# A change to a kernel

A Trainium2 kernel in raw Bass. Each change is traced through the code before it is run; then its result is given, and at the end why.

## The inputs

From the reference program:

~~~python
D_MODEL = 1024
BATCH = 1
SEQ = 512
DEPTH = 2
N_EVEN = (DEPTH + 1) // 2
N_ODD = DEPTH // 2
GDN_HEAD_DIM = 128
GDN_WIDTH = D_MODEL // 2
GDN_HEADS = GDN_WIDTH // GDN_HEAD_DIM
CONV_K = 4
CHUNK = 64
S5_WIDTH = D_MODEL - GDN_WIDTH
S5_GROUP = 16
S5_GROUPS = S5_WIDTH // S5_GROUP
S5_STATE = 64
SB_HEAD_DIM = 128
SB_HEADS = D_MODEL // SB_HEAD_DIM
QBLOCK = 128
FFN_HIDDEN = -(-8 * D_MODEL // (3 * 256)) * 256
EVEN_IN = 4 * GDN_WIDTH + 2 * GDN_HEADS + S5_WIDTH
NORM_EPS = 1e-6
kernel_name = "hybrid_gdn_s5_stickbreak_adaln"
~~~

The reference program's inputs, by name, type and shape:

~~~text
x: float32 [1, 512, 1024]
c: float32 [1, 1024]
ada_w: float32 [2, 1024, 6144]
ada_b: float32 [2, 6144]
norm_mix_w: float32 [2, 1024]
norm_ffn_w: float32 [2, 1024]
ffn_w_in: float32 [2, 1024, 5632]
ffn_w_out: float32 [2, 2816, 1024]
hy_w_in: float32 [1, 1024, 2568]
hy_conv_w: float32 [1, 4, 1536]
hy_a_log: float32 [1, 4]
hy_dt_bias: float32 [1, 4]
hy_head_norm_w: float32 [1, 128]
s5_lam_re: float32 [1, 32, 64]
s5_lam_im: float32 [1, 32, 64]
s5_log_dt: float32 [1, 32]
s5_b_re: float32 [1, 32, 64, 16]
s5_b_im: float32 [1, 32, 64, 16]
s5_c_re: float32 [1, 32, 16, 64]
s5_c_im: float32 [1, 32, 16, 64]
s5_d: float32 [1, 512]
s5_glu_w: float32 [1, 512, 512]
s5_glu_b: float32 [1, 512]
hy_w_out: float32 [1, 1024, 1024]
sb_w_in: float32 [1, 1024, 3072]
sb_w_out: float32 [1, 1024, 1024]
final_norm_w: float32 [1024]
~~~

## The kernel

This version passes the check below. Parts that the changes do not touch are left out, as marked.

~~~python
from contextlib import ExitStack
import numpy as np
import concourse.bass as bass
from concourse import mybir
F32 = mybir.dt.float32
F32R = mybir.dt.float32r
I32 = mybir.dt.int32
ALU = mybir.AluOpType
ACT = mybir.ActivationFunctionType
AX = mybir.AxisListType
P = 128
T = 512
D = 1024
KT = D // P
# ... lines 15 to 17 left out
NH = 4
# ... lines 19 to 26 left out
B_U, B_QKV, B_Z, B_GLU, B_OUT0, B_FF0 = 0, 4, 16, 20, 24, 32
FF_UNITS = 2 * (HALVES[0] + HALVES[1]) + 2 * 16
B_SB = B_FF0 + FF_UNITS
# ... lines 30 to 50 left out
def trunk(nc, x, c, ada_w, ada_b, norm_mix_w, norm_ffn_w, ffn_w_in, ffn_w_out, hy_w_in, hy_conv_w,
# ... lines 52 to 55 left out
    with ctx:
        base = -(-nc.sbuf_base // 64) * 64
        def at(name, offset, shape, dt=F32):
            return nc.alloc_sbuf_tensor_at(name, shape, dt, offset=base + round(offset * KB))
# ... lines 60 to 63 left out
        hn_hi = at("hn_hi", 64, [P, KT, T], F32R)
        hn_lo = at("hn_lo", 80, [P, KT, T], F32R)
        ff_hi = at("ff_hi", 96, [P, 12, T], F32R)
        ff_lo = at("ff_lo", 120, [P, 12, T], F32R)
        ada1_in = [at(f"ada1_in{s}", 144 + 12 * s, [P, 3072]) for s in range(2)]
        ada1_acc = at("ada1_acc", 168, [P, 3072])
# ... lines 70 to 86 left out
        m_pair, u_pair = (t[:, :, :].rearrange("p (i two) m -> p i two m", two=2) for t in (m_in, u_rows))
# ... lines 88 to 94 left out
        pw_re, pw_im = (at(n, 176.25 + 0.5625 * i, [P, SC + 1, PAIRS])
                        for i, n in enumerate(("pw_re", "pw_im")))
        f_co = at("f_co", 177.375, [P, 2, PAIRS])
        y_s5 = at("y_s5", 162, [P, 4, SC, NC])
# ... lines 99 to 104 stand in the diff
            return at(name, offset, [P, NH, TT, P])
        cq, ck, cv = (conv[:, w_, :, :].rearrange("p h (c i) -> p h c i", c=TT) for w_ in range(3))
# ... lines 107 to 122 left out
        out_tok = at("out_tok", 64, [P, TT, D])
# ... lines 124 to 128 left out
        ident, ones, triu, tril, below = (small(n, [P, P])
# ... lines 130 to 166 left out
        CONV, NMIX, NFFN, NFIN, GLUB, HNW = 0, 48, 64, 80, 88, 92
        banks = ctx.enter_context(nc.psum_tensor("banks", [P, 8, T], F32))
        bank = [banks[:, i, :] for i in range(8)]
# ... lines 170 to 172 left out
        def sem(name):
            return ctx.enter_context(nc.semaphore(name))
        raw_in = [sem(f"raw{s}_loaded") for s in range(2)]
        hi_done, lo_done = sem("weights_hi_done"), sem("weights_lo_done")
        block_done, block_free = sem("block_done"), sem("block_free")
# ... lines 178 to 183 left out
        xn_tok, xn_t, xn_done = sem("x_normed"), sem("x_normed_turned"), sem("x_normed_copied")
        ada0_ld = [sem(f"ada0_loaded{s}") for s in range(2)]
# ... lines 186 to 191 stand in the diff
        sq_done, sq_added, ss_done = sem("squares_ready"), sem("squares_added"), sem("mean_square_ready")
        sd_done, diag_done, rb_done = sem("norm_root_ready"), sem("norm_diag_ready"), sem("norm_rows_ready")
# ... lines 194 to 210 left out
        g_done, gc_sum, gc_diff, gates = (sem(n) for n in (
# ... lines 212 to 223 left out
        o_done, o_sq_done, o_root, on_done, mo_hi_done, mo_done = (sem(n) for n in (
# ... lines 225 to 262 left out
        def _(sp):
            def load_slot(n, s, views, first=False):
                if not first:
                    sp.wait_ge(lo_done, n - 1)
                for dst, src in views:
                    sp.dma_start(dst, src).then_inc(raw_in[s], 16)
            def cols(wt, col, k=KT, width=256):
                def views(s):
                    half = k // 2
                    dst = raw[s][:, 0:k * width].rearrange("p (k m) -> p k m", k=k)
                    src = wt[:, bass.ds(col, width)].rearrange("(k p) m -> p k m", p=P)
                    return [(dst[:, 0:half, :], src[:, 0:half, :]), (dst[:, half:k, :], src[:, half:k, :])]
                return views
            def ada0_tile(part, t):
                n = 8 * part + t
                if n >= 18:
                    sp.wait_ge(ada_used, n - 1)
                src = ada_w[0].rearrange("(p t) n -> p t n", t=8)[:, t, part * D:(part + 1) * D]
                sp.dma_start(ada0_in[n % 2][:, :], src).then_inc(ada0_ld[n % 2], 16)
            x_rows = x[0].rearrange("(t p) d -> p t d", p=P)
            for t in range(TT):
                sp.dma_start(x_tok[:, t, :], x_rows[:, t, :]).then_inc(x_in, 16)
            w = hy_w_in[0]
            U0 = 4 * W + 2 * NH
            for g in range(8):
                rows = ada_w[0].rearrange("(p t) n -> p t n", t=8)[:, 2 * (g % 4):2 * (g % 4) + 2, :]
                sp.dma_start(ada_first[g // 2][:, 2 * (g % 2):2 * (g % 2) + 2, :],
                             rows[:, :, (g // 4) * D:(g // 4 + 1) * D]).then_inc(first_ld[g], 16)
# ... lines 291 to 295 left out
            sp.wait_ge(hn_done, KT)
            sp.dma_start(skip[:, :, :].rearrange("p g h -> p (g h)"), s5_d.to_broadcast([GH, W]))\
              .then_inc(skip_in, 16)
            for t in range(4):
                sp.wait_ge(block_free, B_U + t + 1)
# ... lines 301 to 303 left out
            sp.wait_ge(u_out, 64)
# ... lines 305 to 307 left out
            for n in range(5, 8):
                load_slot(n, n % 2, cols(w, 256 * (n - 2))(n % 2))
            sp.wait_ge(v_done, 1)
            for t in range(8):
                ada0_tile(2, t)
                if t % 4 == 3:
                    load_slot(8 + t // 4, t // 4, cols(w, 256 * (6 + t // 4))(t // 4))
            for t in range(2):
                ada0_tile(3, t)
            for t in range(2, 7):
                ada0_tile(3, t)
            sp.wait_ge(k_done, 8)
            sp.wait_ge(skip_done, 1)
            for j in range(1, SC):
                sp.dma_start(m_in[j * GH:(j + 1) * GH, :, j * GH:P],
                             m_in[0:GH, :, 0:P - j * GH]).then_inc(m_done, 16)
            ada0_tile(3, 7)
            for s in range(2):
# ... lines 326 to 350 stand in the diff
                    def in_slots(i):
                        for s in range(2):
                            sp.wait_ge(lo_done, slot + 2 * i + s - 1)
                            dst = raw[s][:, :].rearrange("p (k two m) -> p k two m", k=KT, two=2)
                            for two in range(2):
                                src = ffn_w_in[layer][:, bass.ds(two * F + (first + s) * P + i * 256, P)]
                                sp.dma_start(dst[:, :, two, :], src.rearrange("(k p) m -> p k m", p=P))\
                                  .then_inc(raw_in[s], 16)
                    with sp.Fori(0, n_f // 2) as i:
                        in_slots(i)
                    slot += n_f
                    rows = ffn_w_out[layer][first * P:(first + n_f) * P, :]
                    with sp.Fori(0, 2) as i:
                        for s in range(4):
                            load_slot(slot + 4 * i + s, s % 2,
                                      cols(rows, 512 * i + 128 * s, k=n_f, width=P)(s % 2))
                    slot += 8
                    first += n_f
            ffn(0, 16)
            with sp.Fori(0, 2) as i:
                for pair in range(2):
                    for kind in range(3):
                        s = (3 * pair + kind) % 2
                        load_slot(54 + 6 * i + 3 * pair + kind, s,
                                  cols(sb_w_in[0], kind * D + 256 * pair + 512 * i)(s))
            early, late = sb_w_out[0][0:6 * P, :], sb_w_out[0][6 * P:8 * P, :]
            with sp.Fori(0, 2) as i:
                for s in range(2):
                    load_slot(66 + 2 * i + s, s, cols(early, 512 * i + 256 * s, k=6)(s))
            for s in range(2):
                load_slot(70 + s, s, cols(late, 512 * s, k=2, width=512)(s))
            ffn(1, 72)
            for t in range(TT):
                if t < 3:
                    sp.wait_ge(tok_dve, t + 1)
                else:
                    sp.wait_ge(tok_act, 1)
                sp.dma_start(out[0].rearrange("(t p) d -> p t d", p=P)[:, t, :],
                             out_tok[:, t, :]).then_inc(out_sem, 16)
            sp.wait_ge(out_sem, 16 * TT)
        @block.tensor
        def _(pe):
            def pass3(o, lh, ll, rh, rl, first, last):
# ... lines 394 to 400 stand in the diff
                for k in range(k_tiles):
                    if last_tile is not None and k == k_tiles - 1:
# ... lines 403 to 408 stand in the diff
            def four_blocks(slot, unit, rhs_hi, rhs_lo, k_tiles=KT, first=False):
                for s in range(2):
                    slot_ready(slot + s)
                    for j in range(2):
                        r = 2 * s + j
# ... lines 414 to 420 stand in the diff
                        pe.wait_ge(block_free, unit + two - 3)
                mh, ml = halves_of(whi[0]), halves_of(wlo[0])
                for k in range(KT):
                    pe.wait_ge(hn_done, 8 * n + k + 1)
                    for two in range(2):
                        last = pass3(bank[pair[two]][:, :], mh[:, k, two, :], ml[:, k, two, :], hn_hi[:, k, :],
# ... lines 427 to 439 stand in the diff
                for c_ in range(TT):
                    pe.matmul(bank[6][:, c_:c_ + 1], sq_sum[:, c_ * P:(c_ + 1) * P],
                              ones[:, 0:1], start=False, stop=False)
                pe.wait_ge(sq_done, 8 * n)
                for c_ in range(TT):
                    last = pe.matmul(bank[6][:, c_:c_ + 1], last_sq[:, c_ * P:(c_ + 1) * P],
                                     ones[:, 0:1], start=False, stop=c_ == TT - 1)
# ... lines 447 to 460 stand in the diff
                    for k in range(KT):
                        m = 8 * (part + n) + k
                        last = pe.matmul(bank[b][:, m:m + 1], acc[:, k * P:(k + 1) * P], ones[:, 0:1],
                                         start=True, stop=True)
                last.then_inc(mod_sum, 1)
# ... lines 466 to 470 left out
            def shift_tile(t):
                pe.wait_ge(first_ld[t // 2], 16)
                if t == 0:
                    pe.wait_ge(c_ready, 1)
                    pe.wait_ge(sq_zero, 1)
                    pe.matmul(bank[4][:, 0:KT], ones[:, :], sq_sum[:, 0:KT], start=True, stop=False)
# ... lines 477 to 506 left out
            pe.wait_ge(ada_used, 8)
# ... lines 508 to 538 left out
            def w_turned(first, n):
                pe.wait_ge(wt_done, 2)
                pe.wait_ge(ba_copied, 1)
                for q in range(first, first + n):
# ... lines 543 to 546 left out
                        pe.wait_ge(w_done, q - 2)
                    for r in range(4):
                        i = 4 * (q % 4) + r
# ... lines 550 to 562 stand in the diff
            pe.wait_ge(w_done, 8)
            pe.wait_ge(g_abs, 1)
            pe.wait_ge(u_in, 16 * SC)
            for part in range(2):
                for hb in range(2):
                    b = 4 + 2 * part + hb
                    for r in range(8):
                        for par in range(2):
                            i = 8 * hb + r
                            last = pe.matmul(bank[b][64 * par:64 * par + 64, r * NC:(r + 1) * NC],
                                             w_in[2 * part + hb][:, r, 64 * par:64 * par + 64],
                                             u_rows[:, 2 * i + par, :], start=True, stop=True)
                    last.then_inc(p_sum, 1)
            def squares_summed(w_, heads):
                for hd in heads:
                    pe.wait_ge(qk_sq, NH * w_ + hd + 1)
                    for c_ in range(TT):
                        last = pe.matmul(bank[6 - w_][:, TT * hd + c_:TT * hd + c_ + 1],
                                         tmp_o[hd % 2][:, c_ * P:(c_ + 1) * P], ones[:, 0:1],
                                         start=True, stop=True)
                    last.then_inc(qk_sum, 1)
            def taps():
# ... lines 585 to 589 left out
                pe.wait_ge(block_free, B_QKV + 6)
                for r in range(4):
                    for q, b in enumerate(TAP_BANKS):
                        pe.matmul(bank[b][0:48, r * P:(r + 1) * P], both_re[:, 4 * q + r, :],
                                  v_re[:, 4 * q + r, 0:SC, :], start=True, stop=False)
                    for q, b in enumerate(TAP_BANKS):
# ... lines 596 to 599 left out
            def gate_sums():
# ... lines 601 to 604 left out
                pe.matmul(bank[7][:, 356:372], ones[:, :], gl, start=True, stop=True).then_inc(gc_sum, 1)
            def after_third():
                squares_summed(1, (0, 1))
                gate_sums()
            blocks_then(4, B_QKV + 4, {2: lambda: squares_summed(0, (0, 1))})
# ... lines 610 to 620 stand in the diff
                    pe.wait_ge(drained[q % 4], q // 4)
                for c_ in range(n):
# ... lines 623 to 630 left out
            pe.wait_ge(mod_done, 2)
# ... lines 632 to 675 left out
                mul("d2t", hd, Da, DaT)
            for hd in range(NH):
# ... lines 678 to 683 stand in the diff
                mul("d4t", hd, Db, DbT)
            for hd in range(NH):
                wait_drained(pe, "d4t", hd)
                wait_drained(pe, "x1", hd)
                mul("x2", hd, DaT, X)
# ... lines 689 to 696 stand in the diff
                mul("x3", hd, DbT, X)
            pe.wait_ge(ys_done, 1)
            pe.wait_ge(mod_done, 3)
            four_blocks(10, B_GLU, ys_hi, ys_lo, k_tiles=4)
# ... lines 701 to 732 left out
            for c_ in range(TT):
                for hd in range(NH):
                    if c_ == 0:
# ... lines 736 to 740 left out
                        pe.wait_ge(block_free, B_OUT0)
# ... lines 742 to 747 left out
                for hd in range(NH):
# ... lines 749 to 752 left out
                    if c_ == TT - 1:
                        last.then_inc(o_done, 1)
# ... lines 755 to 770 left out
            for r in range(4):
                if r == 2:
# ... lines 773 to 777 left out
                    slot_ready(13)
# ... lines 779 to 783 left out
            for r in range(4, 8):
                if r % 2 == 0:
                    slot_ready(12 + r // 2)
                mixed(r, s5_half + gdn_half).then_inc(block_done, 1)
            norm(1)
            def to_tokens(k):
                pe.wait_ge(h_scaled, 8 * 4 + k + 1)
                if k >= 2:
                    pe.wait_ge(fin_copied, k - 1)
                for t in range(TT):
# ... lines 794 to 802 stand in the diff
                            pe.wait_ge(block_free, unit + 4 * i + r - 3)
                            mh = whi[s][:, :].rearrange("p (k two m) -> p k two m", k=KT, two=2)
                            ml = wlo[s][:, :].rearrange("p (k two m) -> p k two m", k=KT, two=2)
# ... lines 806 to 816 stand in the diff
                    else:
                        with pe.Fori(0, n_f // 2) as i:
# ... lines 819 to 827 stand in the diff
                            slot_ready(slot + m)
                            pe.wait_ge(block_free, unit + 2 * m - 3)
                            gemm(s, s % 2, 0, ff_hi, ff_lo, n_f, P, units=2,
                                 last_tile=unit if m == 0 else None)
# ... lines 832 to 838 stand in the diff
                            gemm(s, s % 2, 0, ff_hi, ff_lo, n_f, P, units=2,
# ... lines 840 to 846 stand in the diff
                s, unit = (p_ + kind) % 2, B_SB + 6 * p_ + m
                if j == 0:
                    slot_ready(54 + 3 * p_ + kind)
                pe.wait_ge(block_free, unit - 1)
                mh = whi[s][:, :].rearrange("p (k m) -> p k m", k=KT)
                ml = wlo[s][:, :].rearrange("p (k m) -> p k m", k=KT)
                if kind < 2:
                    for k in range(KT):
                        last = pass3(bank[7 - j][:, :], mh[:, k, j * P:(j + 1) * P],
                                     ml[:, k, j * P:(j + 1) * P], hn_hi[:, k, :], hn_lo[:, k, :],
                                     k == 0, k == KT - 1)
                else:
                    for tt in range(2):
                        t0 = (2 * j + tt) * P
                        for k in range(KT):
                            last = pass3(bank[7 - j][:, tt * 256:(tt + 1) * 256],
                                         hn_hi[:, k, t0:t0 + P], hn_lo[:, k, t0:t0 + P],
# ... lines 864 to 867 left out
            def scores(hd):
                if hd % 2 == 0:
                    pe.wait_ge(block_free, B_SB + 3 * hd + 6)
# ... lines 871 to 903 left out
            def first_heads(m, ks=range(6)):
# ... lines 905 to 907 left out
                if 0 in ks:
                    pe.wait_ge(block_free, B_OUT1 + m - 1)
                mh = whi[s][:, 0:1536].rearrange("p (k m) -> p k m", k=6)
                ml = wlo[s][:, 0:1536].rearrange("p (k m) -> p k m", k=6)
                for k in ks:
                    last = pass3(bank[7 - j][:, :], mh[:, k, j * P:(j + 1) * P],
                                 ml[:, k, j * P:(j + 1) * P], ff_hi[:, k, :], ff_lo[:, k, :],
# ... lines 915 to 917 left out
            def last_heads(m):
                s = m // 4
                if m % 4 == 0:
                    slot_ready(70 + s)
# ... lines 922 to 924 left out
                for k in range(2):
                    last = pass3(bank[b][:, :], mh[:, k, c_], ml[:, k, c_], ff_hi[:, 6 + k, :],
                                 ff_lo[:, 6 + k, :], m < 6 and k == 0, k == 1)
                if m % 2 == 0:
# ... lines 929 to 936 stand in the diff
                a, b = 2 * p_, 2 * p_ + 1
                project(p_ + 1, 0)
# ... lines 939 to 982 left out
        def _(act):
# ... lines 984 to 1030 left out
            act.activation(rstd[:, :], ss[:, :], ACT.Sqrt, bias=EPS_C, scale=1.0 / D).then_inc(sd_done, 1)
# ... lines 1032 to 1048 left out
            def hi(n, s, width=2048, first=False):
# ... lines 1050 to 1052 left out
                act.activation(whi[s][:, 0:width], raw[s][:, 0:width], ACT.Copy).then_inc(hi_done, 1)
            def hi_at(n0, i, per, s, width=2048):
                act.wait_ge(raw_in[s], 32 * (n0 // 2 + 1) + 16 * per * i)
                act.wait_ge(block_done, 2 * (n0 - 1) + 2 * per * i)
                act.activation(whi[s][:, 0:width], raw[s][:, 0:width], ACT.Copy).then_inc(hi_done, 1)
# ... lines 1058 to 1064 left out
            def norm(n, shift):
                norm_root(n)
                norm_hi(n, shift)
            def square(value, n, m, i=None):
                at_ = m if i is None else m + 4 * i
                act.wait_ge(block_free, value)
# ... lines 1071 to 1081 left out
            for r in range(4):
                act.wait_ge(block_done, B_U + r + 1)
                act.activation(u_perm[:, r, :, :], perm(bank[r]), ACT.Copy).then_inc(block_free, 1)
# ... lines 1085 to 1088 left out
            def squares(n):
                hd, w_ = n % NH, n // NH
# ... lines 1091 to 1093 left out
                act.activation(tmp_o[hd % 2][:, :], conv[:, w_, hd, :], ACT.Square).then_inc(qk_sq, 1)
            def qkv(i):
# ... lines 1096 to 1101 left out
                def silu(r):
                    act.wait_ge(block_free, B_QKV + 4 * i + r + 1)
# ... lines 1104 to 1152 left out
            act.wait_ge(gc_diff, 1)
# ... lines 1154 to 1177 left out
            for r in range(4):
                act.wait_ge(block_done, B_Z + 4)
                act.activation(z_act[:, r, :], bank[r], ACT.Silu).then_inc(block_free, 1)
# ... lines 1181 to 1198 left out
            for r in range(4):
# ... lines 1200 to 1202 left out
                act.activation(tmp[r % 2][:, :], bank[r], ACT.Sigmoid,
                               bias=vb[:, GLUB + r:GLUB + r + 1]).then_inc(block_free, 1)
# ... lines 1205 to 1214 left out
            for hd in range(NH):
                act.wait_ge(o_done, hd + 1)
# ... lines 1217 to 1231 left out
            def ffn(layer, slot, unit, n):
                act.preload_act_table(ACT.Silu)
                hidden = FT * layer
                for half, n_f in enumerate(HALVES):
                    with act.Fori(0, n_f // 2) as i:
                        for s in range(2):
                            m = hidden + 2 * i + s
                            act.wait_ge(block_done, unit + 4 * i + 2 * s + 1)
# ... lines 1240 to 1244 left out
                    slot, unit, hidden = slot + n_f, unit + 2 * n_f, hidden + n_f
# ... lines 1246 to 1262 left out
                    slot, unit = slot + 8, unit + 16
# ... lines 1264 to 1269 left out
            def projected(p_, m):
# ... lines 1271 to 1273 left out
                if kind < 2:
                    act.activation(sb_qk[:, kind, n + j, :], bank[b], ACT.Copy,
                                   scale=float(P) ** -0.5 if kind == 0 else 1.0).then_inc(block_free, 1)
                else:
                    act.activation(sb_v[:, 2 * j:2 * j + 2, n:n + 2, :],
                                   bank[7 - j].rearrange("p (t h d) -> p t h d", t=2, h=2), ACT.Copy)\
                       .then_inc(block_free, 1)
# ... lines 1281 to 1301 left out
            def out_hi(hd):
                act.wait_ge(sb_o, hd + 1)
                act.activation(ff_hi[:, hd, :], bank[hd % 2], ACT.Copy).then_inc(sbo_hi, 1)
# ... lines 1305 to 1344 left out
            for m in range(KT):
                if m < 2:
                    act.wait_ge(out_added, m + 1)
                else:
                    act.wait_ge(block_free, B_OUT1 + 6 + m - 1)
# ... lines 1350 to 1358 left out
            act.activation(rstd[:, :], ss[:, :], ACT.Sqrt, bias=EPS_C, scale=1.0 / D).then_inc(sd_done, 1)
# ... lines 1360 to 1362 left out
        def _(dve):
# ... lines 1364 to 1401 left out
            def ada0_tile(part, t):
                n = 8 * part + t
                acc = ada0_acc[part % 2]
                if n == 6:
                    dve.wait_ge(c_ready, 1)
                if t == 0 and part % 2 == 0 and part > 0:
                    dve.wait_ge(mod_sum, part // 2)
# ... lines 1409 to 1414 stand in the diff
                if t == 0 or n == 6:
                    TS(acc[:, :], src, c_act[:, t:t + 1], None, MUL).then_inc(ada_used, 7 if n == 6 else 1)
                else:
                    dve.wait_ge(ada_used, n)
                    STT(acc[:, :], src, c_act[:, t:t + 1], acc[:, :], MUL, ADD)\
                        .then_inc(ada_used, 1)
# ... lines 1421 to 1427 stand in the diff
                TTO(sq_sum[:, :], sq_sum[:, :], sq[:, :], ADD).then_inc(sq_added, 1)
            def lo(n, s, width=2048):
                dve.wait_ge(hi_done, n + 1)
                TTO(wlo[s][:, 0:width], raw[s][:, 0:width], whi[s][:, 0:width].bitcast(F32), SUB)\
                    .then_inc(lo_done, 1)
            def lo_half(n, half):
                dve.wait_ge(hi_done, n + 1)
                s, c_ = n % 2, slice(1024 * half, 1024 * half + 1024)
                return TTO(wlo[s][:, c_], raw[s][:, c_], whi[s][:, c_].bitcast(F32), SUB)
            def norm_diag(n):
                dve.wait_ge(sd_done, n + 1)
                step(dve.reciprocal(rstd[:, :], rstd[:, :]))
# ... lines 1440 to 1446 stand in the diff
                    lo_half(slot, 0)
                dve.wait_ge(rb_done, n)
                def scaled(k):
# ... lines 1450 to 1453 left out
                def rest(k):
                    dve.wait_ge(hi_norm, 8 * n + k + 1)
                    STT(hn_lo[:, k, :], tmp[k % 2][:, :], mod[:, shift + k:shift + k + 1],
                        hn_hi[:, k, :].bitcast(F32), ADD, SUB).then_inc(hn_done, 1)
# ... lines 1458 to 1463 left out
                if slot is not None:
                    lo_half(slot, 1).then_inc(lo_done, 1)
            def norm(n, scale_w, shift, slot=None):
                norm_diag(n)
                norm_apply(n, scale_w, shift, slot)
# ... lines 1469 to 1531 left out
            dve.wait_ge(mod_sum, 1)
            TTO(mod[:, 0:8], bank[4][:, 0:KT], ada_bias[:, 0:8], ADD)
            TTO(mod[:, 8:16], bank[7][:, 8:16], ada_bias[:, 8:16], ADD).then_inc(mod_done, 1)
            dve.wait_ge(mod_done, 1)
            step(STT(n_scale[:, :], mod[:, 8:16], 1.0, vb[:, NMIX:NMIX + 8], ADD, MUL))
            dve.wait_ge(xn_done, KT)
            for k in range(KT):
# ... lines 1539 to 1544 left out
                TTO(hn_lo[:, k, :], tmp[k % 2][:, :], hn_hi[:, k, :].bitcast(F32), SUB).then_inc(hn_done, 1)
# ... lines 1546 to 1582 left out
            def conv_block(i, r):
                dve.wait_ge(conv_tap, 4 * i + r + 1)
                for s in range(1, 4):
                    w_ = CONV + 12 * (3 - s) + 4 * i + r
# ... lines 1587 to 1590 left out
                last.then_inc(block_free, 1)
# ... lines 1592 to 1643 left out
            for r in range(1, 4):
                for t in range(2):
                    ada0_tile(3, 2 * (r - 1) + t)
# ... lines 1647 to 1649 left out
            dve.tensor_copy(s_fac[:, :, :], bank[7][:, 356:372].rearrange("p (c n) -> p c n", c=TT))
            TTO(k_fac[:, :, :], bank[7][:, 356:372].rearrange("p (c n) -> p c n", c=TT), gc[:, :, :], SUB)\
# ... lines 1652 to 1658 stand in the diff
            step(TS(k_root[:, :, :].rearrange("p h c -> p (h c)"), bank[5][:, 0:16], EPS, None, ADD))
            step(dve.reciprocal(k_gain[:, :, :], k_root[:, :, :]))
# ... lines 1661 to 1666 stand in the diff
                q, b, _ = gp(name, hd)
                dve.wait_ge(gdn_done, q + 1)
# ... lines 1669 to 1679 left out
            for t in range(2, 4):
                ada0_tile(4, t)
# ... lines 1682 to 1692 left out
            for t in range(4, 6):
                ada0_tile(4, t)
# ... lines 1695 to 1699 left out
            for t in range(6, 8):
                ada0_tile(4, t)
# ... lines 1702 to 1709 left out
                    .then_inc(x0_done, 1)
            def onto(name, dst, op):
# ... lines 1712 to 1731 stand in the diff
            onto("x3", X, ADD)
            for r in range(4):
                dve.wait_ge(block_free, B_GLU + r + 1)
# ... lines 1735 to 1791 left out
            def residual(value, b, gate, m, units=1):
                dve.wait_ge(block_done, value)
                STT(h[:, m, :], bank[b], mod[:, bass.ds(gate + m, 1)], h[:, m, :], MUL, ADD)\
                    .then_inc(block_free, units)
            def residual_blocks(unit, slot, n, gate, banks_of):
                for m in range(KT):
                    residual(unit + m + 1, banks_of[m], gate, m)
                    if m < KT - 1:
# ... lines 1800 to 1805 stand in the diff
                hidden = FT * layer
# ... lines 1807 to 1813 stand in the diff
                            m = hidden + 2 * i + s
                            dve.wait_ge(block_done, unit + 4 * i + 2 * s + 2)
                            dve.wait_ge(gate_act, m + 1)
                            dve.wait_ge(block_free, unit + 4 * i + 2 * s)
# ... lines 1818 to 1820 left out
                            TTO(ff_lo[:, 2 * i + s, :], tmp[1][:, :], ff_hi[:, 2 * i + s, :].bitcast(F32), SUB)\
                                .then_inc(block_free, 2)
                            if with_ada:
                                dve.wait_ge(ada1_ld[s], 64 * half + 16 * i)
                                dve.wait_ge(ada_used, 46 + 8 * half + s + 2 * i)
                                STT(ada1_acc[:, :], ada1_in[s][:, :], c_act[:, bass.ds(i * 2 + (s - 2), 1)],
                                    ada1_acc[:, :], MUL, ADD).then_inc(ada_used, 1)
# ... lines 1828 to 1834 stand in the diff
                            for s in range(4):
                                residual(unit + 8 * i + 2 * s + 2, s, gate, 4 * i + s, units=2)
                                lo(slot + 2 + s + 4 * i, s % 2, n_f * P if s < 2 else 2048)
                    else:
                        for m in range(KT):
                            residual(unit + 2 * m + 2, m % 4, gate, m, units=2)
                            if final:
                                if m >= 2:
                                    dve.wait_ge(fin_t, m - 1)
                                dve.wait_ge(block_free, unit + 2 * m + 2)
# ... lines 1845 to 1848 left out
                            if m < 6 or (layer == 0 and m == 6):
                                lo(slot + 2 + m, m % 2, n_f * P if m < 6 else 2048)
# ... lines 1851 to 1857 stand in the diff
                    dve.wait_ge(sb_lo, hd)
                STT(e_b[:, :], zb[hd % 2][:, :], -1.0, zb[hd % 2][:, :], MUL, MIN).then_inc(sb_abs, 1)
                if between is not None:
                    between()
# ... lines 1862 to 1871 left out
            def out_lo(hd):
                dve.wait_ge(sbo_hi, hd + 1)
                TTO(ff_lo[:, hd, :], bank[hd % 2], ff_hi[:, hd, :].bitcast(F32), SUB).then_inc(sbo_done, 1)
# ... lines 1875 to 1919 left out
            for m in range(KT):
# ... lines 1921 to 1929 left out
                else:
                    last.then_inc(block_free, 1)
# ... lines 1932 to 1947 left out
        def _(pool):
# ... lines 1949 to 1988 left out
            for part, src in enumerate((s5_c_re, s5_c_im)):
                rows = src[0].rearrange("(q g) h p -> (g h) q p", q=4)
                for two in range(2):
                    pool.dma_start(c_raw[:, part, :, 64 * two:64 * two + 64], rows).then_inc(c_raw_in, 16)
# ... lines 1993 to 2061 left out
            for hd in range(NH):
                pool.wait_ge(qd_done, hd + 1)
                wait_drained(pool, "kt", hd)
                pool.tensor_tensor(kd_tok[:, hd, :, :], k_tok[:, hd, :, :], bc(k_fac[:, :, hd], P), MUL)\
                    .then_inc(kd_done, 1)
# ... lines 2067 to 2072 stand in the diff
                        pool.wait_ge(ada_used, 45 + 8 * half + s + 2 * i)
                        pool.wait_ge(block_done, B_FF0)
                        src = ada_w[1].rearrange("(p t) n -> p (t n)", t=8)[
                            :, bass.ds(i * (2 * 6 * D) + (s - 2) * 6 * D + half * 3 * D, 3 * D)]
                        pool.dma_start(ada1_in[s][:, :], src).then_inc(ada1_ld[s], 16)
_INS = ["x", "c", "ada_w", "ada_b", "norm_mix_w", "norm_ffn_w", "ffn_w_in", "ffn_w_out", "hy_w_in",
        "hy_conv_w", "hy_a_log", "hy_dt_bias", "hy_head_norm_w", "s5_lam_re", "s5_lam_im",
        "s5_log_dt", "s5_b_re", "s5_b_im", "s5_c_re", "s5_c_im", "s5_d", "s5_glu_w", "s5_glu_b",
        "hy_w_out", "sb_w_in", "sb_w_out", "final_norm_w"]
# ... lines 2082 to 2095 left out
~~~

## The check

Each version is built for the chip and then run in the instruction-level simulator with its race detector on. The run must end, and the outputs must be finite and agree with the reference within bounds. A version can fail by a data race, a semaphore race, a deadlock, NaN or inf, wrong values, a read of memory that it has not written, or a refusal by the build. The simulator fills memory that was never written with NaN and refuses most reads of bytes that still belong to an earlier tile.

## Change 1, to the kernel above

~~~diff
--- before.py
+++ after.py
@@ -99,6 +99,8 @@
         ys_hi, ys_lo = at("ys_hi", 154, [P, 4, T], F32R), at("ys_lo", 182, [P, 4, T], F32R)
         ada0_in = [at(f"ada0_in{s}", 178 + 4 * s, [P, 1024]) for s in range(2)]
         ada0_acc = [at("ada0_acc0", 186, [P, 1024]), at("ada0_acc1", 194.5, [P, 1024])]
+        gate_in = [at(f"gate_in{s}", o, [P, 4, D]) for s, o in enumerate((96, 138))]
+        gate_acc = at("gate_acc", 112, [P, 1024])
         conv = at("conv", 96, [P, 3, NH, T])
         z_act = at("z_act", 170, [P, NH, T])
         def gdn(name, offset):
@@ -186,6 +188,7 @@
         first_ld = [sem(f"ada_first{g}_loaded") for g in range(8)]
         ba_rows, ba_copied = sem("ba_rows_summed"), sem("ba_rows_copied")
         ada1_ld = [sem(f"ada1_loaded{s}") for s in range(2)]
+        gate_ld = [sem(f"ada_gate{s}_loaded") for s in range(2)]
         both_done = sem("both_groups_ready")
         sq_zero, shift_sum = sem("square_sums_zeroed"), sem("shift_columns_summed")
         ada_used, mod_sum, mod_done = sem("ada_tiles_used"), sem("mod_summed"), sem("mod_ready")
@@ -326,25 +329,24 @@
                 load_slot(10 + s, s, cols(s5_glu_w[0], 256 * s, k=4)(s))
             for t in range(8):
                 ada0_tile(4, t)
-            for t in range(2):
-                ada0_tile(5, t)
             for i in range(SC):
                 if i == 0:
                     for q in range(4):
                         wait_drained(sp, "y", q)
                 sp.dma_start(y_dram[i].rearrange("(g h) c -> h g c", h=GH),
                              u_rows[i * GH:(i + 1) * GH, :, :]).then_inc(y_out, 16)
-            for t in range(2, 4):
-                ada0_tile(5, t)
             sp.wait_ge(y_out, 128)
             for t in range(4):
                 sp.dma_start(y_s5[:, t, :, :],
                              y_dram[:, t * P:(t + 1) * P, :].rearrange("i p c -> p i c")).then_inc(y_in, 16)
-            for t in range(4, 8):
-                ada0_tile(5, t)
-            with sp.Fori(0, 2) as i:
-                for s in range(2):
-                    load_slot(12 + 2 * i + s, s, cols(hy_w_out[0], 512 * i + 256 * s)(s))
+            for s in range(2):
+                load_slot(12 + s, s, cols(hy_w_out[0], 256 * s)(s))
+            sp.wait_ge(o_done, NH)
+            for s in range(2):
+                sp.dma_start(gate_in[s][:, :, :], ada_w[0].rearrange("(p t) n -> p t n", t=8)[
+                    :, 4 * s:4 * s + 4, 5 * D:6 * D]).then_inc(gate_ld[s], 16)
+            for s in range(2):
+                load_slot(14 + s, s, cols(hy_w_out[0], 512 + 256 * s)(s))
             def ffn(layer, slot):
                 first = 0
                 for half, n_f in enumerate(HALVES):
@@ -394,7 +396,10 @@
                 pe.matmul(o, lh, rh, start=first, stop=False)
                 pe.matmul(o, lh, rl, start=False, stop=False)
                 return pe.matmul(o, ll, rh, start=False, stop=last)
-            def gemm(b, s, j, rhs_hi, rhs_lo, k_tiles=KT, width=256, units=1, last_tile=None):
+            def mod_column(b, part, k, acc):
+                return pe.matmul(bank[b][:, 8 * part + k:8 * part + k + 1], acc[:, k * P:(k + 1) * P],
+                                 ones[:, 0:1], start=True, stop=True)
+            def gemm(b, s, j, rhs_hi, rhs_lo, k_tiles=KT, width=256, units=1, last_tile=None, between=None):
                 mh = whi[s][:, 0:k_tiles * width].rearrange("p (k m) -> p k m", k=k_tiles)
                 ml = wlo[s][:, 0:k_tiles * width].rearrange("p (k m) -> p k m", k=k_tiles)
                 c0, c1 = j * P, (j + 1) * P
@@ -403,6 +408,8 @@
                         pe.wait_ge(block_free, last_tile)
                     last = pass3(bank[b][:, :], mh[:, k, c0:c1], ml[:, k, c0:c1],
                                  rhs_hi[:, k, :], rhs_lo[:, k, :], k == 0, k == k_tiles - 1)
+                    if between is not None and k < k_tiles - 1:
+                        between(k)
                 last.then_inc(block_done, units)
             def slot_ready(n):
                 pe.wait_ge(lo_done, n + 1)
@@ -414,7 +421,7 @@
                         if not first:
                             pe.wait_ge(block_free, unit + r - 3)
                         gemm(r, s, j, rhs_hi, rhs_lo, k_tiles)
-            def as_tiles_come(slot, unit, n, pair, halves_of):
+            def as_tiles_come(slot, unit, n, pair, halves_of, between=None):
                 slot_ready(slot)
                 if unit > 0:
                     for two in range(2):
@@ -427,13 +434,9 @@
                                      hn_lo[:, k, :], k == 0, k == KT - 1)
                         if k == KT - 1:
                             last.then_inc(block_done, 1)
+                    if between is not None and k < KT - 1:
+                        between(k)
             def norm(n, mods=()):
-                def mod_columns(part):
-                    for k in range(KT):
-                        last = pe.matmul(bank[3][:, 8 * part + k:8 * part + k + 1],
-                                         ada1_acc[:, (part % 3) * D + k * P:(part % 3) * D + (k + 1) * P],
-                                         ones[:, 0:1], start=True, stop=True)
-                    return last
                 last_sq = sq_two[1] if n == 3 else sq
                 pe.wait_ge(sq_added, 8 * n + 7)
                 pe.matmul(bank[6][:, 0:TT], ones[:, :], bd_lower[:, 15:15 + 16 * TT:16], start=True, stop=False)
@@ -447,14 +450,12 @@
                 last.then_inc(ss_done, 1)
                 if mods:
                     pe.wait_ge(ada_used, 64)
-                    mod_columns(mods[0])
+                for part in mods:
+                    for k in range(KT):
+                        mod_column(3, part, k, ada1_acc[:, (part % 3) * D:(part % 3 + 1) * D])
                 pe.wait_ge(diag_done, n + 1)
                 pe.matmul(bank[6][:, :], ones[:, :], diag[:, :, :].rearrange("p c i -> p (c i)"),
                           start=True, stop=True).then_inc(rb_done, 1)
-                for part in mods[1:]:
-                    last = mod_columns(part)
-                if mods:
-                    last.then_inc(mod_sum, 1)
             def mod_parts(part, accs, n_used, b=7):
                 for n, acc in enumerate(accs):
                     pe.wait_ge(ada_used, n_used[n])
@@ -550,13 +551,13 @@
                         last = pe.transpose(bank[W_BANKS[q % 3]][:, r * P:(r + 1) * P],
                                             src[:, i, :, :].rearrange("p j h -> p (j h)"), ident[:, :])
                     last.then_inc(wt_t_done, 1)
-            def blocks_then(slot, unit, then):
+            def blocks_then(slot, unit, then, inside=None):
                 for s in range(2):
                     slot_ready(slot + s)
                     for j in range(2):
                         r = 2 * s + j
                         pe.wait_ge(block_free, unit + r - 3)
-                        gemm(r, s, j, hn_hi, hn_lo)
+                        gemm(r, s, j, hn_hi, hn_lo, between=inside if r == 3 else None)
                         if r in then:
                             then[r]()
             blocks_then(2, B_QKV, {0: lambda: w_turned(0, 3), 1: after_second, 2: lambda: w_turned(6, 2)})
@@ -610,11 +611,17 @@
             taps()
             pe.wait_ge(k_done, 2)
             blocks_then(6, B_QKV + 8, {0: lambda: squares_summed(0, (2, 3)), 2: after_third})
-            def third_and_fourth_parts():
-                pe.wait_ge(gc_diff, 1)
-                mod_parts(2, ada0_acc, (24, 32))
-            blocks_then(8, B_Z, {0: lambda: squares_summed(1, (2, 3)),
-                                 2: third_and_fourth_parts})
+            def third_and_fourth_parts(k):
+                if 1 <= k < 5:
+                    half, part = (k - 1) % 2, 2 + (k - 1) // 2
+                    if half == 0:
+                        pe.wait_ge(gc_diff, 1)
+                        pe.wait_ge(ada_used, 8 * part + 8)
+                    for m in range(4 * half, 4 * half + 4):
+                        last = mod_column(7, part, m, ada0_acc[part % 2])
+                    if k == 4:
+                        last.then_inc(mod_sum, 1)
+            blocks_then(8, B_Z, {0: lambda: squares_summed(1, (2, 3))}, third_and_fourth_parts)
             def product(name, hd, f, n=TT):
                 q, b, _ = gp(name, hd)
                 if q >= 4:
@@ -678,6 +685,12 @@
                 wait_drained(pe, "d2t", hd)
                 pe.wait_ge(x0_done, hd + 1)
                 mul("x1", hd, DbT, X)
+                if hd == 0:
+                    pe.wait_ge(block_free, B_Z + 4)
+                    pe.wait_ge(ada_used, 40)
+                for k in range(2 * hd, 2 * hd + 2):
+                    last = mod_column(3, 4, k, ada0_acc[0])
+            last.then_inc(mod_sum, 1)
             for hd in range(NH):
                 wait_drained(pe, "d2", hd)
                 mul("d4", hd, DbT, Db)
@@ -689,8 +702,6 @@
             for hd in range(NH):
                 wait_drained(pe, "d4", hd)
                 mul("d8t", hd, Da, DaT)
-            pe.wait_ge(block_free, B_Z + 4)
-            mod_parts(4, ada0_acc, (40, 48), 3)
             for hd in range(NH):
                 wait_drained(pe, "d8t", hd)
                 wait_drained(pe, "x2", hd)
@@ -794,9 +805,25 @@
                     last = pe.transpose(bank[4 + k % 2][:, t * P:(t + 1) * P],
                                         tmp[k % 2][:, t * P:(t + 1) * P], ident[:, :])
                 last.then_inc(fin_t, 1)
+            def gate_part(k):
+                if k == 1:
+                    pe.wait_ge(ada_used, 48)
+                last = mod_column(7, 5, k, gate_acc)
+                if k == KT - 2:
+                    mod_column(7, 5, k + 1, gate_acc).then_inc(mod_sum, 1)
+            def late_last(k):
+                if k < 2:
+                    late_parts(22)(k)
+            def late_parts(first):
+                def column(k):
+                    n = first + k
+                    last = mod_column(5, 6 + n // 8, n % 8, ada1_acc[:, (n // 8) * D:(n // 8 + 1) * D])
+                    if n == 23:
+                        last.then_inc(mod_sum, 1)
+                return column
             def ffn(layer, slot, unit, n):
                 for half, n_f in enumerate(HALVES):
-                    def hidden_blocks(i, s):
+                    def hidden_blocks(i, s, between=None):
                         slot_ready(slot + 2 * i + s)
                         for two in range(2):
                             r = 2 * s + two
@@ -806,11 +833,13 @@
                             for k in range(KT):
                                 last = pass3(bank[r][:, :], mh[:, k, two, :], ml[:, k, two, :],
                                              hn_hi[:, k, :], hn_lo[:, k, :], k == 0, k == KT - 1)
+                                if between is not None and two == 1 and k < KT - 1:
+                                    between(k)
                             last.then_inc(block_done, 1)
                     if half == 0:
                         as_tiles_come(slot, unit, n, (0, 1),
                                       lambda w_: w_[:, :].rearrange("p (k two m) -> p k two m", k=KT, two=2))
-                        hidden_blocks(0, 1)
+                        hidden_blocks(0, 1, gate_part if layer == 0 else None)
                         with pe.Fori(1, n_f // 2) as i:
                             for s in range(2):
                                 hidden_blocks(i, s)
@@ -819,9 +848,6 @@
                             for s in range(2):
                                 hidden_blocks(i, s)
                     slot, unit = slot + n_f, unit + 2 * n_f
-                    if layer == 0 and half == 0:
-                        mod_parts(6 + 3 * half, [ada1_acc[:, r * D:(r + 1) * D] for r in range(3)],
-                                  [56 + 8 * half] * 3)
                     if layer == 1 and half == 1:
                         for m in range(KT):
                             s = m % 4
@@ -832,7 +858,20 @@
                             if m > 0:
                                 to_tokens(m - 1)
                         return
-                    with pe.Fori(0, 2) as i:
+                    first = 0
+                    if layer == 0 and half == 0:
+                        for m in range(3):
+                            slot_ready(slot + m)
+                            pe.wait_ge(block_free, unit + 2 * m - 3)
+                            if m == 0:
+                                pe.wait_ge(ada_used, 56)
+                            gemm(m, m % 2, 0, ff_hi, ff_lo, n_f, P, units=2, last_tile=unit if m == 0 else None,
+                                 between=late_parts(11 * m) if m < 2 else late_last)
+                        slot_ready(slot + 3)
+                        pe.wait_ge(block_free, unit + 3)
+                        gemm(3, 1, 0, ff_hi, ff_lo, n_f, P, units=2)
+                        first = 1
+                    with pe.Fori(first, 2) as i:
                         for s in range(4):
                             slot_ready(slot + 4 * i + s)
                             pe.wait_ge(block_free, unit + 8 * i + 2 * s - 3)
@@ -840,7 +879,7 @@
                                  last_tile=unit if s == 0 else None)
                     slot, unit = slot + 8, unit + 16
             ffn(0, 16, B_FF0, 1)
-            norm(2, mods=(9, 10, 11))
+            norm(2, mods=(9, 10))
             pe.wait_ge(cons_r, 1)
             def project(p_, m):
                 kind, j = m // 2, m % 2
@@ -929,8 +968,13 @@
                     last.then_inc(out_done, 1)
                 else:
                     last.then_inc(block_done, 1)
+            def last_part(k):
+                for m in ((k,) if k < KT - 2 else (k, k + 1)):
+                    last = mod_column(3, 11, m, ada1_acc[:, 2 * D:3 * D])
+                if k == KT - 2:
+                    last.then_inc(mod_sum, 1)
             as_tiles_come(54, B_SB, 2, (7, 5),
-                          lambda w_: w_[:, :].rearrange("p (k two m) -> p k two m", k=KT, two=2))
+                          lambda w_: w_[:, :].rearrange("p (k two m) -> p k two m", k=KT, two=2), last_part)
             for m in range(2, 6):
                 project(0, m)
             for p_ in range(3):
@@ -1409,6 +1453,9 @@
                 if n < 16:
                     dve.wait_ge(first_ld[n // 2], 16)
                     src = ada_first[n // 4][:, n % 4, :]
+                elif part == 5:
+                    dve.wait_ge(gate_ld[t // 4], 16)
+                    src, acc = gate_in[t // 4][:, t % 4, :], gate_acc
                 else:
                     dve.wait_ge(ada0_ld[n % 2], 16 * (n // 2 - 7))
                     src = ada0_in[n % 2][:, :]
@@ -1421,7 +1468,7 @@
             def mod_parts(n, part, parts=2):
                 dve.wait_ge(mod_sum, n + 1)
                 c_ = slice(8 * part, 8 * (part + parts))
-                b = 3 if n in (2, 4) else 7
+                b = {2: 3, 4: 5, 5: 3}.get(n, 7)
                 TTO(mod[:, c_], bank[b][:, c_], ada_bias[:, c_], ADD).then_inc(mod_done, 1)
             def add_square(n, k):
                 dve.wait_ge(sq_done if n else x_done, (8 * (n - 1) + k + 1) if n else k + 1)
@@ -1440,7 +1487,7 @@
                 TTO(diag[:, :, :], ident[:, :].unsqueeze(1).to_broadcast([P, TT, P]), bc(rstd[:, :], P), MUL)\
                     .then_inc(diag_done, 1)
             def norm_apply(n, scale_w, shift, slot=None):
-                dve.wait_ge(mod_done, (1, 3, 4, 5)[n])
+                dve.wait_ge(mod_done, (1, 3, 5, 6)[n])
                 step(STT(n_scale[:, :], mod[:, shift + 8:shift + 16], 1.0, vb[:, scale_w:scale_w + 8],
                          ADD, MUL))
                 if slot is not None:
@@ -1652,7 +1699,6 @@
                 .then_inc(gc_diff, 1)
             for t in range(6, 8):
                 ada0_tile(3, t)
-            mod_parts(1, 2)
             dve.wait_ge(qk_sum, 2 * NH)
             TS(q_eps[:, :, :].rearrange("p h c -> p (h c)"), bank[6][:, 0:16], EPS, P * EPS, ADD, MUL)\
                 .then_inc(q_cols, 1)
@@ -1661,6 +1707,7 @@
             dve.wait_ge(beta_done, 1)
             step(TTO(k_gain[:, :, :], k_gain[:, :, :], beta[:, :, :].rearrange("p c h -> p h c"), MUL))
             TS(k_minus[:, :, :], k_gain[:, :, :], -1.0, None, MUL).then_inc(k_cols, 1)
+            mod_parts(1, 2)
             for t in range(2):
                 ada0_tile(4, t)
             def product(name, hd):
@@ -1712,20 +1759,12 @@
                 for hd in range(NH):
                     src, free = product(name, hd)
                     TTO(dst[:, hd, :, :], dst[:, hd, :, :], src, op).then_inc(free, 1)
-            for t in range(2):
-                ada0_tile(5, t)
             onto("x1", X, ADD)
-            for t in range(2, 4):
-                ada0_tile(5, t)
+            mod_parts(2, 4, 1)
             for hd in range(NH):
                 src, free = product("d4t", hd)
                 dve.tensor_copy(DaT[:, hd, :, :], src).then_inc(free, 1)
-            for t in range(4, 6):
-                ada0_tile(5, t)
             onto("x2", X, ADD)
-            for t in range(6, 8):
-                ada0_tile(5, t)
-            mod_parts(2, 4)
             dve.wait_ge(ys_hi_done, 1)
             TTO(ys_lo[:, :, :], y_s5[:, :, :, :].rearrange("p k j c -> p k (j c)"),
                 ys_hi[:, :, :].bitcast(F32), SUB).then_inc(ys_done, 1)
@@ -1800,6 +1839,9 @@
                         add_square(n, m)
                     if m % 2 and m < KT - 1:
                         lo(slot + 2 + m // 2, (m // 2) % 2)
+                    if m < 4:
+                        for t in range(2 * m, 2 * m + 2):
+                            ada0_tile(5, t)
             residual_blocks(B_OUT0, 12, 1, 16, (4, 5, 6, 7, 0, 1, 2, 3))
             norm(1, NFFN, 24, 17)
             def ffn(layer, slot, unit, n, gate):
@@ -1807,7 +1849,7 @@
                 for half, n_f in enumerate(HALVES):
                     if layer == 0:
                         if half == 1:
-                            dve.wait_ge(mod_sum, 4)
+                            dve.wait_ge(mod_sum, 5)
                         step(dve.memset(ada1_acc[:, :], 0.0))
                     def hidden_tiles(i, with_ada):
                         for s in range(2):
@@ -1828,7 +1870,8 @@
                     ada_steps(dve, layer, n_f, hidden_tiles)
                     slot, unit, hidden = slot + n_f, unit + 2 * n_f, hidden + n_f
                     if layer == 0 and half == 0:
-                        mod_parts(3, 6, 3)
+                        mod_parts(3, 5, 1)
+                        mod_parts(4, 6, 3)
                     final = layer == 1 and half == 1
                     if half == 0:
                         with dve.Fori(0, 2) as i:
@@ -1851,7 +1894,7 @@
                     slot, unit = slot + 8, unit + 16
             ffn(0, 16, B_FF0, 1, 40)
             norm(2, NMIX + 8, 48, 55)
-            mod_parts(4, 9, 3)
+            mod_parts(5, 9, 3)
             def scores(hd, between=None):
                 dve.wait_ge(sbz_done, hd + 1)
                 if hd > 0:
@@ -2067,6 +2110,7 @@
                 pool.wait_ge(kd_done, hd + 1)
                 pool.tensor_tensor(rk_tok[:, hd, :, :], k_tok[:, hd, :, :], bc(gc_exp[:, :, hd], P), MUL)\
                     .then_inc(rk_done, 1)
+            pool.wait_ge(ada_used, 48)
             for half in range(2):
                 with pool.Fori(1, 5) as i:
                     for s in range(2):
~~~

### Trace

1. The hunks, in order.
 - Allocation adds `gate_in` at 96 and 138 KB (16 KB each), `gate_acc` at 112 (4 KB), and the `gate_ld` semaphores.
 - SP drops the part 5 `ada0_tile` loads. It loads slots 12 and 13, waits `o_done`, loads both `gate_in` halves, then loads slots 14 and 15.
 - PE adds `mod_column` and a `between` callback in `gemm`, `as_tiles_come` and `blocks_then`. `norm` no longer increments `mod_sum`.
 - PE puts parts 2 and 3 inside block r=3 of slots 8 and 9 (bank 7), and part 4 inside the `x1` products (bank 3).
 - PE `gate_part` puts part 5 in bank 7 within `hidden_blocks(0, 1)`. `late_parts`/`late_last` put parts 6 to 8 in bank 5 within output blocks 0 to 2 of layer 0, half 0. `norm(2)` takes parts 9 and 10, and `last_part` takes part 11 (bank 3).
 - DVE moves `mod_parts(1, 2)`, splits off parts 4 and 5, renumbers, and runs the part 5 tiles in `residual_blocks`.
 - Pool waits `ada_used` 48 before the later `ada1` loads.

2. Do the semaphore numbers agree? PE raises `mod_sum` to 1 (parts 0 and 1), 2 (k==4 in block r=3), 3 (after the `x1` loop), 4 (`gate_part` k==6), 5 (`late_parts` n==23) and 6 (`last_part` k==6). DVE's `mod_parts(n, ...)` waits n+1: 2, 3, 4, 5, 6. `mod_done` then runs 1 to 6. `norm_apply` waits (1, 3, 5, 6): n=1 needs parts 3 and 4, ready at 3; n=2 needs 6 and 7, ready at 5; n=3 needs 9 and 10, ready at 6. The numbering agrees.

3. Parts 2 and 3: callback k=1 takes columns 0 to 3 of part 2, k=2 columns 4 to 7, and k=3 and 4 do part 3. The waits are `ada_used` 24 and 32. DVE issues `ada0_tile(3, 6..7)` before waiting on `qk_sum`, and PE's `squares_summed(1, (2, 3))` comes before r=3. DVE's `mod_parts(1, 2)` now precedes `ada0_tile(4, 0)`, which overwrites `ada0_acc[0]` behind `mod_sum` 2. No cycle here.

4. Part 4: PE waits `ada_used` 40 at hd=0 of `x1`. DVE's calls `ada0_tile(4, 6..7)` are printed before the `x0_done` increment that `x1` already waits on. Columns 2*hd and 2*hd+1 cover 0 to 7. The wait `block_free` B_Z+4 needs ACT's z copies, whose position relative to the gdn steps rests partly on omitted lines. Nothing printed shows a conflict.

5. Part 5: `residual_blocks` runs tiles 2m and 2m+1 for m=0..3, waiting `gate_ld[0]`, then `gate_ld[1]`. SP issues those after slots 12 and 13 and after `o_done`, which does not need the residuals. `ada_used` goes 40 to 48. `gate_acc` at 112 to 116 KB lies under `ff_hi` tiles 8 and 9, which are written in hidden trip i=4. `gate_part` reads it in trip 0, in columns k=1..7. PE's later `block_done` values come after those reads on PE's ordered matmul stream. `gate_in[1]` reaches `ada1_in`; Pool's wait on `ada_used` 48 covers its printed loads. The older gdn tenants of 138 to 154 are mostly in omitted lines, so nothing is claimed about them.

6. Now the late parts. The hidden width is 22 tiles, and `ff_hi` holds 12, so with n_f = 12 each gemm calls `between` for k=0..10. With m=0, n is 0..10; with m=1, n is 11..21; with m=2, `late_last` takes k=0 and 1, giving n=22 and 23. All 24 columns appear once. The only increment to `mod_sum` 5 is at n==23, so it sits inside output block m=2.

7. What must hold before block m=2 starts? PE executes `slot_ready(slot + m)` and `pe.wait_ge(block_free, unit + 2 * m - 3)`. At entry slot = 16+12 = 28 and unit = 32+24 = 56. For m=2 that is `lo_done` >= 31 and `block_free` >= 57.

8. Who supplies `block_free` 57? Each of the 12 hidden tiles adds 2 through the `ff_lo` write, so the hidden phase ends at 56. The gemm's `last_tile=unit` waits exactly that 56 for the last hidden tile. Blocks m=0 and m=1 wait 53 and 55 and can run (given slots 28 and 29). The next increment is `residual(..., units=2)` for output block 0, on DVE, taking the count to 58.

9. Who supplies `lo_done` 31? Before `ffn`, `residual_blocks` converts slots 14, 15 and 16, and `norm` converts 17, so the conversions run two slots ahead. The printed output loop is `residual(unit + 8 * i + 2 * s + 2, ...)` followed by `lo(slot + 2 + s + 4 * i, ...)`. At i=0, s=0 that is slot 30, the 31st conversion. It also sits after the first residual.

10. Where does DVE stand? Its program after `ada_steps` is `slot, unit, hidden = ...`, then `mod_parts(3, 5, 1)`, then `mod_parts(4, 6, 3)`, and only then the `with dve.Fori(0, 2)` residual loop. `mod_parts(3, ...)` waits `mod_sum` 4, which `gate_part` gave in hidden trip 0. `mod_parts(4, ...)` executes `dve.wait_ge(mod_sum, 5)`. That needs column n=23 in block 2. Block 2 needs `block_free` 57, which needs the residual behind this very wait.

11. Could another engine raise the count? ACT's `block_free` copies belong to the u, z, GLU and attention phases. In the FFN the printed waits `unit + 4 * i + 2 * s` and `last_tile=unit` fit only increments of 2 from the `ff_lo` write and 2 per residual. An extra increment would break `last_tile`. Even then `lo_done` 31 would still be missing, since slot 30's conversion is printed only in that loop. The previous version summed these parts before any output gemm, so DVE's wait there had no such dependency.

12. Can DVE pass the blocked wait? The Trainium skill's architecture overview gives each engine its own instruction stream, and its PSUM page calls the VectorE queue strict FIFO. The residual cannot start past the wait. The cycle is PE block 2 -> DVE residual 0 -> DVE wait on `mod_sum` 5 -> PE block 2, on every schedule.

13. Remaining places, briefly. `last_part` writes bank 3 columns 88 to 95 while the projections use banks 7 and 5. DVE's mapping {2: 3, 4: 5, 5: 3}, with 7 as default, matches the PE banks. `ada_steps` for half 1 waits `mod_sum` 5, beyond the stuck point.

14. Weighing: no earlier fault is established by the printed lines. The circular wait in layer 0, half 0 is certain once reached, and it should appear as a run that stops with PE and DVE waiting on each other.

Verdict before the run: it deadlocks (chance of passing: 3 in 100).

### Result

The version deadlocked.

~~~text
DeadlockException: Deadlock detected!
simulate(): machine quiescent with 6 timeline(s) still parked — deadlock:
  Core 0: DVE waits for PE, PE waits for DVE.
  The program has branches, so an instruction said to be still to come may never run.
  Core 0: DVE is stuck at I-8226 (TensorTensor, kernel.py:1472): mod_summed (Sem141) is 4 and must be >= 5. PE I-3316 (Matmult, kernel.py:400) would add 1, but comes 8 instructions after I-3308, where PE is stuck; 1 more instruction would add to it.
  Core 0: PE is stuck at I-3308 (EventSemaphore, just before kernel.py:396): weights_lo_done (Sem103) is 30 and must be >= 31. DVE I-8255 (TensorTensor, kernel.py:1478) would add 1, but comes 8 instructions after I-8226, where DVE is stuck; 47 more instructions would add to it.
  Core 0: SP is stuck at I-9455 (FusedRegOps, just before kernel.py:271): weights_lo_done (Sem103) is 30 and must be >= 31. DVE I-8255 (TensorTensor, kernel.py:1478) would add 1, but comes 8 instructions after I-8226, where DVE is stuck; 47 more instructions would add to it.
  Core 0: PL is stuck at I-9414 (EventSemaphore, just before kernel.py:2121): ada_tiles_used (Sem140) is 56 and must be >= 57. DVE I-8384 (TensorScalarPtr, kernel.py:1868) would add 1, but comes 54 instructions after I-8226, where DVE is stuck; 1 more instruction would add to it.
  Core 0: ACT is stuck at I-6605 (RegisterAlu, just before kernel.py:1101): raw0_loaded (Sem100) is 512 and must be >= 544. SP I-403 (DMACopy, kernel.py:271) adds 16 on each pass of its loop, and SP is stuck in that loop at I-9455; 31 more instructions would add to it.
~~~

## Trying a fix

Steps 7 to 10 found it: PE lacks weights_lo_done 31, DVE lacks mod_summed 5. Eleven calls in each of two blocks leave columns 22 and 23 behind block 2; both must fit in block 1. The split also leaves gate 40 unguarded by `mod_done`.

~~~diff
--- before.py
+++ after.py
@@ -812,11 +812,8 @@
                 if k == KT - 2:
                     mod_column(7, 5, k + 1, gate_acc).then_inc(mod_sum, 1)
-            def late_last(k):
-                if k < 2:
-                    late_parts(22)(k)
             def late_parts(first):
                 def column(k):
-                    n = first + k
-                    last = mod_column(5, 6 + n // 8, n % 8, ada1_acc[:, (n // 8) * D:(n // 8 + 1) * D])
+                    for n in range(first + k, first + k + (2 if k == 10 else 1)):
+                        last = mod_column(5, 6 + n // 8, n % 8, ada1_acc[:, (n // 8) * D:(n // 8 + 1) * D])
                     if n == 23:
                         last.then_inc(mod_sum, 1)
@@ -867,5 +864,5 @@
                                 pe.wait_ge(ada_used, 56)
                             gemm(m, m % 2, 0, ff_hi, ff_lo, n_f, P, units=2, last_tile=unit if m == 0 else None,
-                                 between=late_parts(11 * m) if m < 2 else late_last)
+                                 between=late_parts(12 * m) if m < 2 else None)
                         slot_ready(slot + 3)
                         pe.wait_ge(block_free, unit + 3)
@@ -1873,4 +1870,5 @@
                         mod_parts(3, 5, 1)
                         mod_parts(4, 6, 3)
+                        dve.wait_ge(mod_done, 5)
                     final = layer == 1 and half == 1
                     if half == 0:
~~~

Each block now sums twelve columns, so column 23 raises `mod_sum` to 5 in block 1, which needs only `lo_done` 30 and `block_free` 55. DVE then reaches residual 0. The wait on `mod_done` 5 is met by DVE's own two adds and orders the gate before its readers. What remains is a race hidden by the stop, likely around bank 3 or the later read of `ada1_acc`; success looks more likely than not. Chance of passing: 84 in 100.

The patched version passed the check.

The run confirms that the cycle is gone and that later lines pass; the patched version was not run on a chip. Moving two columns into block 1 cures the fault. Block 2 no longer carries any column; the summing stays spread over blocks 0 and 1. The try speaks of a remaining race around bank 3 or `ada1_acc`; the run, with its race detector on, found none. The added `dve.wait_ge(mod_done, 5)` orders the write of gate 40 before the residuals, but no run tested it alone, so its need is not proven.

## Why change 1 failed

The deciding rule comes from the code and the message: each queue's wait needs an increment that stands behind the other's wait. Before the change, PE summed parts 6 to 8 with `mod_parts` ahead of the output loop, so DVE's wait needed no output block. The Trainium skill's PSUM page gives VectorE a strict FIFO queue, so a chip would hang as well (not run).

The trace in hindsight. The forecast was right, by the real cause. Steps 7 to 10 decided it. The closing chain in steps 10 and 12 runs through `block_free` 57; the message shows PE parked one wait earlier, at `lo_done` 31, which steps 7 and 9 had derived. Step 5 is false where it says `gate_part` reads "in columns k=1..7": `between` runs for k=0..6 and k=6 adds column 7, so columns 0 to 7 are read, column 0 ahead of the `ada_used` 48 wait. The patched version keeps this; PE's earlier `hn_done` waits follow the part 5 tiles on DVE. Steps 4 and 5 left z copies and old tenants to omitted lines; the check of the patched version found no fault there. Step 11's doubt about another `block_free` source is settled by the `lo_done` wait. Step 13 misplaces a wait: the printed `dve.wait_ge(mod_sum, 5)` for half 1 stands in `ffn` ahead of the `memset` of `ada1_acc`, before the call of `ada_steps`.

To carry over. When a reduction is spread over later blocks as filler, find the final increment and check that no wait ahead of it in its own queue needs, directly or through another engine, work which the consumer does only after waiting for that increment.
